# A change to a kernel

A Trainium2 kernel in Tile for eight cores. Each change is traced through the code before it is run; then its result is given, and at the end why.

## The inputs

From the reference program:

~~~python
D_MODEL = 1024
BATCH = 1
SEQ = 512
DEPTH = 2
CHUNK = 64
HEAD_DIM = 64
A_HEADS = 8
A_LEFT_CHUNKS = 8
A_BAND = (A_LEFT_CHUNKS + 1) * CHUNK
REL_CLIP = 128
A_WIDTH = A_HEADS * HEAD_DIM
B_HEADS = 8
B_KV_HEADS = 2
B_WINDOW = 128
B_LEFT_CHUNKS = B_WINDOW // CHUNK - 1
B_BAND = (B_LEFT_CHUNKS + 1) * CHUNK
B_WIDTH = B_HEADS * HEAD_DIM
B_KV_WIDTH = B_KV_HEADS * HEAD_DIM
N_BRANCHES = 2
IN_COLS = 3 * A_WIDTH + B_WIDTH + 2 * B_KV_WIDTH + N_BRANCHES * D_MODEL
D_FF = 2816
N_EXPERTS = 8
TOP_K = 2
D_FF_EXPERT = 1408
N_DENSE = (DEPTH + 1) // 2
N_MOE = DEPTH // 2
EPS = 1e-6
NEG_INF = -1e30
kernel_name = "hybrid_chunk_relpos_swa_sink_moe"
_drawn_inputs = setup_float32
def setup_float32(seed: int = 0) -> dict:
    key = jax.random.key(0)
    ks = jax.random.split(key, 20)
    def nrm(k, shape, scale):
        return jax.random.normal(k, shape, jnp.float32) * scale
    return {
        "x": nrm(ks[0], (BATCH, SEQ, D_MODEL), 1.0),
        "norm_mix": 1.0 + nrm(ks[1], (DEPTH, D_MODEL), 0.05),
        "w_in": nrm(ks[2], (DEPTH, D_MODEL, IN_COLS), D_MODEL ** -0.5),
        "b_gate": nrm(ks[3], (DEPTH, N_BRANCHES * D_MODEL), 0.1),
        "rel_bias": nrm(ks[4], (DEPTH, A_HEADS, 2 * REL_CLIP + 1), 0.1),
        "sinks": nrm(ks[5], (DEPTH, B_HEADS), 0.5),
        "w_branch_a": nrm(ks[6], (DEPTH, A_WIDTH, D_MODEL), A_WIDTH ** -0.5),
        "w_branch_b": nrm(ks[7], (DEPTH, B_WIDTH, D_MODEL), B_WIDTH ** -0.5),
        "w_out": nrm(ks[8], (DEPTH, D_MODEL, D_MODEL), D_MODEL ** -0.5),
        "norm_ffn": 1.0 + nrm(ks[9], (DEPTH, D_MODEL), 0.05),
        "ffn_w_gate": nrm(ks[10], (N_DENSE, D_MODEL, D_FF), D_MODEL ** -0.5),
        "ffn_w_up": nrm(ks[11], (N_DENSE, D_MODEL, D_FF), D_MODEL ** -0.5),
        "ffn_w_down": nrm(ks[12], (N_DENSE, D_FF, D_MODEL), D_FF ** -0.5),
        "w_router": nrm(ks[13], (N_MOE, D_MODEL, N_EXPERTS), D_MODEL ** -0.5),
        "moe_w_gate": nrm(ks[14], (N_MOE, N_EXPERTS, D_MODEL, D_FF_EXPERT), D_MODEL ** -0.5),
        "moe_w_up": nrm(ks[15], (N_MOE, N_EXPERTS, D_MODEL, D_FF_EXPERT), D_MODEL ** -0.5),
        "moe_w_down": nrm(ks[16], (N_MOE, N_EXPERTS, D_FF_EXPERT, D_MODEL), D_FF_EXPERT ** -0.5),
        "norm_final": 1.0 + nrm(ks[17], (D_MODEL,), 0.05),
    }
def setup_float32(seed=0):
    import zlib
    import numpy as np
    out = dict(_drawn_inputs(seed))
    spreads = {}
    factors = {'b_gate': 3.989, 'rel_bias': 2.921, 'sinks': 3.804}
    for name, (base, spread) in spreads.items():
        noise = np.random.default_rng([zlib.crc32(name.encode()), seed]).standard_normal(out[name].shape)
        drawn = base * np.exp(spread * noise) if base else spread * noise
        out[name] = __import__('jax').numpy.asarray(drawn.astype(out[name].dtype))
    for name, factor in factors.items():
        out[name] = (out[name] * factor).astype(out[name].dtype)
    return out
def setup_inputs():
    return {k: jnp.asarray(v).astype(jnp.bfloat16) for k, v in setup_float32(0).items()}
~~~

## The kernel

This version passes the check below. Lines that stand in the diff are not repeated here, as marked.

~~~python
from concourse import mybir, bass
from concourse.masks import make_identity
from concourse.kernels.custom_comms.mesh import tile_mesh_allgather_device, tile_mesh_alltoall_device
BF = mybir.dt.bfloat16
F16 = mybir.dt.float16
F32 = mybir.dt.float32
ACT = mybir.ActivationFunctionType
OP = mybir.AluOpType
AX = mybir.AxisListType
G = [list(range(8))]
W8 = ("core_a", "core_b", "hbm")
C = 160
EPS = 1e-6
NEG = -1e30
def input_shard_spec():
    return {
        "x": (None, W8, None),
        "rel_bias": (None, W8, None),
        "sinks": (None, W8),
        "ffn_w_gate": (None, None, W8),
        "ffn_w_up": (None, None, W8),
        "ffn_w_down": (None, W8, None),
        "moe_w_gate": (None, W8, None, None),
        "moe_w_up": (None, W8, None, None),
        "moe_w_down": (None, W8, None, None),
    }
def kernel(tc, ins, outs):
    nc = tc.nc
    pe, dve, act, pool, sp = nc.tensor, nc.vector, nc.scalar, nc.gpsimd, nc.sync
    with tc.sbuf_pool(name="wts", bufs=1) as wp, tc.sbuf_pool(name="cst", bufs=1) as cp, \
            tc.sbuf_pool(name="wrk", bufs=1) as sb, tc.psum_pool(name="ps", bufs=8) as pp, \
# ... lines 32 to 40 stand in the diff
        act.dma_start(out=gstg[32:40], in_=ins["norm_final"].rearrange("(k p) -> k p", p=128))
        sp.dma_start(out=gstg[40:44], in_=ins["b_gate"].rearrange("l (b r) -> (l b) r", b=2)[:, bass.ds(pid * 128, 128)])
        wqk, wv, wgt, wab, wo = [], [], [], [], []
        NOSYNC = mybir.DependencyInfo(mybir.DependencyClass.NoSync, mybir.DependencyReason.DATA)
        SYNC = mybir.DependencyInfo(mybir.DependencyClass.Sync, mybir.DependencyReason.DATA)
        hist = []
# ... lines 47 to 54 stand in the diff
                tc.add_manual_dep(d.ins, anchor[0].ins.name, SYNC, reason="window")
                anchor[0] = None
            hist.append(d)
        def load_qkv(l):
            wqk.append(wp.tile([128, 8, 256], BF, name=f"wqk{l}", tag="wqk"))
            wv.append(wp.tile([128, 8, 128], BF, name=f"wv{l}", tag="wv"))
            win = ins["w_in"][l].rearrange("(k p) c -> p k c", p=128)
            for t, c0, src in (
                (wqk[l], 0, pid * 64), (wqk[l], 64, pid * 64 + 1536),
                (wqk[l], 128, pid * 64 + 512), (wqk[l], 192, (pid // 4) * 64 + 2048),
                (wv[l], 0, pid * 64 + 1024), (wv[l], 64, (pid // 4) * 64 + 2176),
            ):
                ld(t[:, :, c0:c0 + 64], win[:, :, bass.ds(src, 64)])
        def load_g(l):
            wgt.append(wp.tile([128, 8, 256], BF, name=f"wgt{l}", tag="wgt"))
            win = ins["w_in"][l].rearrange("(k p) c -> p k c", p=128)
            for b in range(2):
                for h in range(2):
                    ld(wgt[l][:, 4 * h:4 * h + 4, b * 128:(b + 1) * 128], win[:, 4 * h:4 * h + 4, bass.ds(pid * 128 + (2304 + b * 1024), 128)])
        def load_ab(l):
            wab.append(wp.tile([128, 8, 1024], BF, name=f"wab{l}", tag="wab"))
# ... lines 76 to 103 stand in the diff
            for f in range(0, 11, 2):
# ... lines 105 to 131 stand in the diff
        for l in range(2):
            dve.tensor_copy(extt[:, l, 257:384], rbt[:, l, 256:257].to_broadcast([1, 127]))
            dve.tensor_copy(crow[:, l], rbt[:, l, 256:257].to_broadcast([1, 128]))
        act.dma_start(out=ext[:].rearrange("l c -> (l c)").unsqueeze(0), in_=extt[:].rearrange("o l c -> o (l c)"))
        dT = cp.tile([128, 2, 256], BF, name="dT")
        with nc.allow_non_contiguous_dma(reason="toeplitz"):
            e = ext[:]
            src = bass.AP(tensor=e.tensor, offset=e.offset + 1, ap=[[1, 128], [384, 2], [1, 256]])
            act.dma_start(out=dT[:], in_=src)
        for l in range(2):
            dve.memset(dT[0:64, l, 0:64], NEG)
# ... lines 143 to 149 stand in the diff
        slope = cp.tile([128, 1], F32, name="slope")
        pidv = dve.partition_id()
        dve.tensor_copy(slope[:], sl8[:, bass.ds(pidv, 1)])
        bB = []
        for l in range(2):
            t = cp.tile([128, 193], BF, name=f"bB{l}")
            dve.tensor_scalar(t[:, 0:192], it2[:], slope[:], None, OP.mult)
            dve.memset(t[0:64, 128:192], NEG)
# ... lines 158 to 164 stand in the diff
        pool.iota(iop[:], [[1, 128]], base=0, channel_multiplier=-1, allow_small_or_imprecise_dtypes=True)
        ltri = cp.tile([128, 128], BF, name="ltri")
        dve.tensor_scalar(ltri[:], iop[:], 0.0, None, OP.is_gt)
        iof = cp.tile([128, 128], F32, name="iof")
        pool.iota(iof[:], [[1, 128]], base=-127, channel_multiplier=1, allow_small_or_imprecise_dtypes=True)
        jdb = cp.tile([128, 128], BF, name="jdb")
# ... lines 171 to 238 stand in the diff
                     (1, 3): (3, 0), (1, 0): (3, 193), (1, 2): (4, 0), (1, 1): (4, 193)}
            seen = set()
            def bias_mm(bk, c0, n, lhsT, rhs):
# ... lines 242 to 280 stand in the diff
            act.activation(qT[:], qps[:], ACT.Copy, scale=0.125)
            dve.tensor_copy(kT[:], kps[:])
            act.copy(vT[:], vps_[:])
            for hd, i in order:
                bk, c0, n, nn, k0 = SB[(hd, i)]
                p0 = 64 * hd
                pe.matmul(bk[:, c0:c0 + n], qT[p0:p0 + 64, 128 * i:128 * i + 128], kT[p0:p0 + 64, k0:k0 + n], start=False, stop=True, skip_group_check=True)
            v = sb.tile([128, 4, 128], F16, name="v")
            vps = psum((128, 4, 128), F16)
            for t in range(4):
# ... lines 291 to 311 stand in the diff
                dve.tensor_reduce(nmx[:], bk[:, c0:c0 + nn], AX.X, OP.max, negate=True)
                P = sb.tile([128, 512], F16, name="P", bufs=4)
                sm = sb.tile([128, 1], F32, name="sm", bufs=8)
                e = act.activation(P[:, 0:nn], bk[:, c0:c0 + nn], ACT.Exp, bias=nmx[:], accum_out=sm[:])
# ... lines 316 to 322 stand in the diff
                pt = psum()
                PT = sb.tile([128, 512], F16, name="PT", bufs=3)
                blocks = []
                if hd == 1 and i > 0:
                    pe.matmul(pt[64:128, 0:128], P[:, 0:64], dg[:], start=True, stop=True, skip_group_check=True)
                    pe.matmul(pt[:, 128:256], P[:, 64:192], dg[:], start=True, stop=True, skip_group_check=True)
                    if eng is act:
                        act.copy(PT[64:128, 0:128], pt[64:128, 0:128])
                        act.copy(PT[:, 128:256], pt[:, 128:256])
                    else:
                        dve.tensor_copy(PT[64:128, 0:128], pt[64:128, 0:128])
                        dve.tensor_copy(PT[:, 128:256], pt[:, 128:256])
                    blocks = [(i - 1, 64, 0), (i, 0, 128)]
                else:
                    for j in range(n // 128):
                        pe.matmul(pt[:, j * 128:(j + 1) * 128], P[:, j * 128:(j + 1) * 128], dg[:], start=True, stop=True, skip_group_check=True)
                        blocks.append((j, 0, j * 128))
                    if eng is act:
                        act.copy(PT[:, 0:n], pt[:, 0:n])
                    else:
                        dve.tensor_copy(PT[:, 0:n], pt[:, 0:n])
                return PT, blocks
            def pv(hd, i, PT, blocks):
                p0 = 64 * hd
                for x_, (vt, r0, c) in enumerate(blocks):
# ... lines 348 to 379 stand in the diff
                dve.scalar_tensor_tensor(t1[:], gg[:, 4 * c:4 * c + 4, 1], 1.0, psb[:], OP.add, OP.mult)
# ... lines 381 to 394 stand in the diff
                    for k in range(4):
                        for j in range(4):
                            pe.matmul(po[jh][:, j], wo[l][:, 4 * c + k, (4 * jh + j) * 128:(4 * jh + j + 1) * 128], mT[c][:, k],
                                      start=(c == 0 and k == 0 and j == 0), stop=(c == 1 and k == 3), skip_group_check=True)
            xn = []
            for c in range(2):
# ... lines 401 to 466 stand in the diff
        i8 = sb.tile([64, 8], mybir.dt.uint32, name="i8")
        dve.max_with_indices(m8[:], i8[:], lg[:])
# ... lines 469 to 480 stand in the diff
        dve.tensor_scalar(cb2[:], ite[:], i8f[:, 1:2], w2[:, 1:2], OP.is_equal, OP.mult)
        cb = sb.tile([64, 8], F32, name="cb")
# ... lines 483 to 488 stand in the diff
        msh = sb.tile([128, 4], BF, name="msh")
        dve.memset(msh[:, 0:1], 0.0)
        dve.tensor_copy(msh[:, 1:2], mk[:, 0:1])
        dve.tensor_tensor(msh[:, 2:3], msh[:, 1:2], mk[:, 1:2], OP.add)
        dve.tensor_tensor(msh[:, 3:4], msh[:, 2:3], mk[:, 2:3], OP.add)
        pps = psum((128, 4))
        pe.matmul(pps[:], ltri[:], mk[:], start=True, stop=False)
        pe.matmul(pps[:], ones[:], msh[:], start=False, stop=True)
        posm = sb.tile([128, 4], F32, name="posm")
        dve.scalar_tensor_tensor(posm[:], mk[:], -1000.0, pps[:], OP.mult, OP.add)
        S = sb.tile([128, 4, 256], F16, name="S")
# ... lines 500 to 505 stand in the diff
            for k in range(k0, k0 + kn):
                for a in range(4):
                    m = pe.matmul(ps[:, k - k0], hG[k // 4][:, a, (k % 4) * 128:(k % 4 + 1) * 128], S[:, a, 0:C], start=(a == 0), stop=(a == 3))
                    first = first or m
            if k0 % 4 == 0:
                dve.tensor_copy(hg[:, k0:k0 + kn], ps[:])
            else:
                act.copy(hg[:, k0:k0 + kn], ps[:])
        anchor[0] = first
        md = load_md()
        dgw = sb.tile([128, 4, 128], F16, name="dgw")
        for a in range(4):
            dve.tensor_scalar(dgw[:, a], idh[:], cwv[:, a:a + 1], None, OP.mult)
        STw = sb.tile([128, 2, 512], F16, name="STw")
        for s in range(2):
            ps = psum()
# ... lines 522 to 528 stand in the diff
            for b, w in ((0, mg), (1, mu)):
# ... lines 530 to 537 stand in the diff
            for f in range(11):
                pe.matmul(ps[:], aM[:, f, 0:128], md[:, f, h * 512:(h + 1) * 512], start=(f == 0), stop=(f == 10))
            if h == 0:
                dve.tensor_copy(ys[:, 0:512], ps[:])
            else:
                act.copy(ys[:, 512:1024], ps[:])
        ys2 = sb.tile([128, 512], F16, name="ys2")
        ps4 = [psum() for _ in range(4)]
        for f2 in range(6):
            for h in range(2):
                for fp in range(2):
                    f = 2 * f2 + fp
                    if f < 11:
                        g = 2 * h + fp
                        pe.matmul(ps4[g][32 * g:32 * g + 32], aM[:, f, 128:160], md[:, f, h * 512:(h + 1) * 512], start=(f < 2), stop=(f >= 9), skip_group_check=True)
        for g in range(4):
            if g % 2:
                dve.tensor_copy(ys2[32 * g:32 * g + 32], ps4[g][32 * g:32 * g + 32])
            else:
                act.copy(ys2[32 * g:32 * g + 32], ps4[g][32 * g:32 * g + 32])
        def partm(j, ps):
            h = j // 4
# ... lines 560 to 573 stand in the diff
            sp.dma_start(out=ov[h], in_=og[64 * h:64 * h + 64])
~~~

## The check

Each version is built for the chip and then run in the instruction-level simulator with its race detector on. The run must end, and the outputs must be finite and agree with the reference within bounds. A version can fail by a data race, a semaphore race, a deadlock, NaN or inf, wrong values, a read of memory that it has not written, or a refusal by the build. The simulator fills memory that was never written with NaN and refuses most reads of bytes that still belong to an earlier tile. Tile gives a tile its slot at its first write; tiles of one tag take their slots in the order in which the code first writes them, while other ready work may be reordered; a deadlock over slots is found when the kernel is built.

## Change 1, to the kernel above

~~~diff
--- before.py
+++ after.py
@@ -32,9 +32,11 @@
             tc.tile_pool(name="dr", bufs=1, space=bass.MemoryType.DRAM) as dp:
         def psum(shape=(128, 512), dt=F32):
             return pp.tile(list(shape), dt, name="ps", tag="ps")
+        LNEXP = "natural_log_exp_and_others"
+        pid = sp.partition_id()
         xs = cp.tile([64, 1024], BF, name="xs")
-        sp.dma_start(out=xs[:], in_=ins["x"][0])
-        pid = sp.partition_id()
+        act.dma_start(out=xs[:], in_=ins["x"][0])
+        act.preload_act_table_set(LNEXP)
         gstg = cp.tile([44, 128], BF, name="gstg")
         act.dma_start(out=gstg[0:16], in_=ins["norm_mix"].rearrange("l (k p) -> (l k) p", p=128))
         act.dma_start(out=gstg[16:32], in_=ins["norm_ffn"].rearrange("l (k p) -> (l k) p", p=128))
@@ -47,8 +49,8 @@
         anchor = [None]
         def ld(out, in_):
             d = sp.dma_start(out=out, in_=in_)
-            if len(hist) >= 2:
-                tc.add_manual_dep(d.ins, hist[-2].ins.name, SYNC, reason="pace")
+            if len(hist) >= 3:
+                tc.add_manual_dep(d.ins, hist[-3].ins.name, SYNC, reason="pace")
             if hist:
                 tc.add_manual_dep(d.ins, hist[-1].ins.name, NOSYNC, reason="order")
             if anchor[0] is not None:
@@ -76,28 +78,30 @@
             for h in range(4):
                 for b, n in ((0, "w_branch_a"), (1, "w_branch_b")):
                     ld(wab[l][64 * b:64 * b + 64, 2 * h:2 * h + 2], ins[n][l].rearrange("(r p) d -> p r d", p=64)[:, 2 * h:2 * h + 2])
-        def load_o(l):
-            wo.append(wp.tile([128, 8, 1024], BF, name=f"wo{l}", tag="wo"))
-            for h in range(4):
-                ld(wo[l][:, 2 * h:2 * h + 2], ins["w_out"][l].rearrange("(k p) d -> p k d", p=128)[:, 2 * h:2 * h + 2])
-        def load_ffn():
-            ffw = wp.tile([128, 11 * 1024], BF, name="ffw", tag="ffmd")
-            fg = ffw[:, 0:2816].rearrange("p (k c) -> p k c", k=8)
-            fu = ffw[:, 2816:5632].rearrange("p (k c) -> p k c", k=8)
-            fd = ffw[:, 5632:8704].rearrange("p (k c) -> p k c", k=3)
+        def load_o(l, hs):
+            if len(wo) <= l:
+                wo.append(wp.tile([128, 8, 1024], BF, name=f"wo{l}", tag="wo"))
+            for h in hs:
+                ld(wo[l][:, h:h + 1], ins["w_out"][l].rearrange("(k p) d -> p k d", p=128)[:, h:h + 1])
+        ffw = wp.tile([128, 11 * 1024], BF, name="ffw", tag="ffmd")
+        fg = ffw[:, 0:2816].rearrange("p (k c) -> p k c", k=8)
+        fu = ffw[:, 2816:5632].rearrange("p (k c) -> p k c", k=8)
+        fd = ffw[:, 5632:8704].rearrange("p (k c) -> p k c", k=3)
+        def load_fgu():
             for h in range(2):
                 for t, n in ((fg, "ffn_w_gate"), (fu, "ffn_w_up")):
                     ld(t[:, 4 * h:4 * h + 4], ins[n][0].rearrange("(k p) c -> p k c", p=128)[:, 4 * h:4 * h + 4])
-            ld(fd[:, 0:2], ins["ffn_w_down"][0, 0:256].rearrange("(f p) d -> p f d", p=128))
+        def load_fd():
+            ld(fd[:, 0:1], ins["ffn_w_down"][0, 0:128].rearrange("(f p) d -> p f d", p=128))
+            ld(fd[:, 1:2], ins["ffn_w_down"][0, 128:256].rearrange("(f p) d -> p f d", p=128))
             ld(fd[0:96, 2], ins["ffn_w_down"][0, 256:352])
-            return fg, fu, fd
-        moew = {}
+        mg = wp.tile([128, 8, 1408], BF, name="mg")
+        mu = wp.tile([128, 8, 1408], BF, name="mu")
         def load_gu(ch):
-            for n, t in (("moe_w_gate", "mg"), ("moe_w_up", "mu")):
-                if t not in moew:
-                    moew[t] = wp.tile([128, 8, 1408], BF, name=t)
+            for n, t in (("moe_w_gate", mg), ("moe_w_up", mu)):
                 a, b = ((0, 256), (256, 512), (512, 768), (768, 1024), (1024, 1408))[ch]
-                ld(moew[t][:, :, a:b], ins[n][0, 0].rearrange("(k p) c -> p k c", p=128)[:, :, a:b])
+                for h in range(2):
+                    ld(t[:, 4 * h:4 * h + 4, a:b], ins[n][0, 0].rearrange("(k p) c -> p k c", p=128)[:, 4 * h:4 * h + 4, a:b])
         def load_md():
             md = wp.tile([128, 11, 1024], BF, name="md", tag="ffmd")
             mdv = ins["moe_w_down"][0, 0].rearrange("(k p) c -> p k c", p=128)
@@ -105,27 +109,93 @@
                 ld(md[:, f:f + 2], mdv[:, f:f + 2]) if f < 10 else ld(md[:, 10:11], mdv[:, 10:11])
             return md
         load_qkv(0)
+        idb = cp.tile([128, 128], BF, name="idb")
+        make_identity(nc, idb[:])
+        ones = cp.tile([128, 128], BF, name="ones")
+        dve.memset(ones[:], 1.0)
+        epst = cp.tile([128, 1], F32, name="epst")
+        dve.memset(epst[:], EPS)
+        wz = cp.tile([128, 512], BF, name="wz")
+        dve.memset(wz[:], 0.0)
+        def warm(n, cols=512):
+            if n:
+                ps = psum()
+                for _ in range(n):
+                    pe.matmul(ps[:, 0:cols], ones[:], wz[:, 0:cols], start=True, stop=True, skip_group_check=True)
+        xT = [sb.tile([128, 4, 64], F32, name=f"xT{c}", bufs=2) for c in range(2)]
+        xps = psum((128, 8, 64), BF)
+        for k in range(8):
+            pe.transpose(xps[:, k], xs[:, k * 128:(k + 1) * 128], idb[0:64, 0:64])
+        for c in range(2):
+            dve.tensor_copy(xT[c][:], xps[:, 4 * c:4 * c + 4])
+        gps = psum((128, 44), BF)
+        pe.transpose(gps[:], gstg[:], idb[0:44, 0:44])
+        gn = cp.tile([128, 44], F32, name="gn")
+        dve.tensor_copy(gn[:], gps[:])
+        bh = cp.tile([128, 4], F32, name="bh")
+        dve.tensor_scalar(bh[:], gps[:, 40:44], 0.5, None, OP.mult)
+        def rms(xh, gi, tok=False, w=(0, 0, 0)):
+            warm(w[0])
+            ps = psum((128, 64))
+            xg, sqs = [], []
+            for c in range(2):
+                sq = sb.tile([128, 4, 64], BF, name="sq", bufs=2)
+                act.activation(sq[:], xh[c][:], ACT.Square)
+                sqs.append(sq)
+                for k in range(4):
+                    pe.matmul(ps[:], ones[:], sq[:, k], start=(c == 0 and k == 0), stop=(c == 1 and k == 3))
+                warm(w[1 + c])
+            ln = sb.tile([128, 64], F32, name="ln")
+            act.activation(ln[:], ps[:], ACT.Ln, bias=epst[:], scale=1.0 / 1024)
+            rb = sb.tile([128, 64], F32, name="rb")
+            last = act.activation(rb[:], ln[:], ACT.Exp, scale=-0.5)
+            for c in range(2):
+                t = sb.tile([128, 4, 64], F32, name="xg", bufs=2)
+                dve.tensor_tensor(t[:], xh[c][:], gn[:, gi * 8 + 4 * c:gi * 8 + 4 * c + 4].unsqueeze(2).to_broadcast([128, 4, 64]), OP.mult)
+                xg.append(t)
+            hT = [sb.tile([128, 4, 64], F16, name="hT", bufs=2) for c in range(2)]
+            for c in range(4):
+                dve.tensor_tensor(hT[c // 2][:, 2 * (c % 2):2 * (c % 2) + 2], xg[c // 2][:, 2 * (c % 2):2 * (c % 2) + 2], rb[:].unsqueeze(1).to_broadcast([128, 2, 64]), OP.mult)
+            if not tok:
+                return hT, last
+            p1 = psum((64, 1))
+            for c in range(2):
+                for k in range(4):
+                    pe.matmul(p1[:], sqs[c][:, k], ones[:, 0:1], start=(c == 0 and k == 0), stop=(c == 1 and k == 3))
+            l1 = sb.tile([64, 1], F32, name="l1")
+            act.activation(l1[:], p1[:], ACT.Ln, bias=epst[0:64], scale=1.0 / 1024)
+            r1 = sb.tile([64, 1], F32, name="r1")
+            act.activation(r1[:], l1[:], ACT.Exp, scale=-0.5)
+            return hT, last, xg, r1
+        def xchg(pairs, pat, a2a=False, sizes=None):
+            with tc.collective(replica_groups=G, shared_outs=[p[0] for p in pairs], sems=len(pairs)) as cc:
+                for i, p in enumerate(pairs):
+                    d, s_ = p[0], p[1]
+                    kw = {"rearrange" if a2a else "repeat": pat}
+                    inc = cc.remote_dma_broadcast_einops(d, s_, remote_sem=cc.sems[i], sizes=sizes, **kw)
+                    cc.wait_inc(cc.sems[i], inc, acquire=[d])
+        def gather_h(hT):
+            hAt = sb.tile([128, 4, 8, 2, 64], F16, name="hA")
+            hA = [hAt[:, c] for c in range(4)]
+            xchg([(hA[c].rearrange("p r k t -> p r (k t)"), hT[c // 2][:, 2 * (c % 2):2 * (c % 2) + 2].rearrange("p k t -> p (k t)")) for c in range(4)], "R p f -> S p R f")
+            return hA
+        def r8(ap):
+            return ap.rearrange("p (r t) -> p r t", r=8)
+        def table(name, after):
+            pl = act.preload_act_table_set(name)
+            tc.add_manual_dep(pl.ins, after.ins.name, NOSYNC, reason="table")
+        hT, e_ = rms(xT, 0)
+        table("exp_and_others", e_)
+        hA0 = gather_h(hT)
         rbt = cp.tile([1, 2, 257], BF, name="rbt")
         act.dma_start(out=rbt[:], in_=ins["rel_bias"].rearrange("l o c -> o l c"))
         ext = dp.tile([2, 384], BF, name="ext")
         snk = cp.tile([128, 2], BF, name="snk")
         act.dma_start(out=snk[:], in_=ins["sinks"].rearrange("l o -> o l").to_broadcast([128, 2]))
-        wr = cp.tile([128, 8, 8], BF, name="wr")
-        act.dma_start(out=wr[:], in_=ins["w_router"][0].rearrange("(k p) e -> p k e", p=128))
-        idb = cp.tile([128, 128], BF, name="idb")
-        make_identity(nc, idb[:])
         idh = cp.tile([128, 128], F16, name="idh")
         dve.tensor_copy(idh[:], idb[:])
-        idf = cp.tile([64, 64], F32, name="idf")
-        dve.tensor_copy(idf[:], idb[0:64, 0:64])
-        onf = cp.tile([64, 128], F32, name="onf")
-        dve.memset(onf[:], 1.0)
-        ones = cp.tile([128, 128], BF, name="ones")
-        dve.memset(ones[:], 1.0)
         onesr = cp.tile([1, 256], BF, name="onesr")
         dve.memset(onesr[:], 1.0)
-        mhalf = cp.tile([64, 1], F32, name="mhalf")
-        dve.memset(mhalf[:], -0.5)
         crow = cp.tile([1, 2, 128], BF, name="crow")
         extt = cp.tile([1, 2, 384], BF, name="extt")
         dve.tensor_copy(extt[:, :, 0:257], rbt[:])
@@ -143,7 +213,8 @@
         it = cp.tile([128, 192], F32, name="it")
         pool.iota(it[:], [[-1, 192]], base=64, channel_multiplier=1, allow_small_or_imprecise_dtypes=True)
         it2 = cp.tile([128, 192], F32, name="it2")
-        act.activation(it2[:], it[:], ACT.Abs)
+        dve.tensor_scalar(it2[:], it[:], -1.0, None, OP.mult)
+        dve.tensor_tensor(it2[:], it2[:], it[:], OP.max)
         sl8 = cp.tile([128, 8], F32, name="sl8")
         for h in range(8):
             dve.memset(sl8[:, h:h + 1], -(2.0 ** -(h + 1)))
@@ -158,7 +229,7 @@
             dve.memset(t[64:128, 0:64], NEG)
             dve.tensor_copy(t[:, 192:193], snk[:, l:l + 1])
             bB.append(t)
-        itc = cp.tile([128, 256], F32, name="itc")
+        itc = cp.tile([128, 256], F16, name="itc")
         pool.iota(itc[:, 0:128], [[1, 128]], base=-1000, channel_multiplier=0, allow_small_or_imprecise_dtypes=True)
         pool.iota(itc[:, 128:256].rearrange("p (g c) -> p g c", g=4), [[0, 4], [1, 32]], base=-872, channel_multiplier=0, allow_small_or_imprecise_dtypes=True)
         iop = cp.tile([128, 128], F32, name="iop")
@@ -171,68 +242,7 @@
         dve.tensor_scalar(jdb[:], iof[:], 0.0, None, OP.is_equal)
         ite = cp.tile([64, 8], F32, name="ite")
         pool.iota(ite[:], [[1, 8]], base=0, channel_multiplier=0, allow_small_or_imprecise_dtypes=True)
-        wr32 = cp.tile([128, 8, 8], F32, name="wr32")
-        dve.tensor_copy(wr32[:], wr[:])
-        gps = psum((128, 44), BF)
-        pe.transpose(gps[:], gstg[:], idb[0:44, 0:44])
-        gn = cp.tile([128, 44], F32, name="gn")
-        dve.tensor_copy(gn[:], gps[:])
-        bh = cp.tile([128, 4], F32, name="bh")
-        dve.tensor_scalar(bh[:], gps[:, 40:44], 0.5, None, OP.mult)
-        xT = [sb.tile([128, 4, 64], F32, name=f"xT{c}", bufs=2) for c in range(2)]
-        xps = psum((128, 8, 64), BF)
-        for k in range(8):
-            pe.transpose(xps[:, k], xs[:, k * 128:(k + 1) * 128], idb[0:64, 0:64])
-        for c in range(2):
-            dve.tensor_copy(xT[c][:], xps[:, 4 * c:4 * c + 4])
-        def rms(xh, gi, f32=False):
-            ps = psum((64, 1))
-            xg = []
-            for c in range(2):
-                sq = sb.tile([128, 4, 64], BF, name="sq", bufs=2)
-                act.activation(sq[:], xh[c][:], ACT.Square)
-                for k in range(4):
-                    pe.matmul(ps[:], sq[:, k], ones[:, 0:1], start=(c == 0 and k == 0), stop=(c == 1 and k == 3))
-            ms = sb.tile([64, 1], F32, name="ms")
-            dve.tensor_scalar(ms[:], ps[:], 1.0 / 1024, EPS, OP.mult, OP.add)
-            for c in range(2):
-                t = sb.tile([128, 4, 64], F32, name="xg", bufs=2)
-                dve.tensor_tensor(t[:], xh[c][:], gn[:, gi * 8 + 4 * c:gi * 8 + 4 * c + 4].unsqueeze(2).to_broadcast([128, 4, 64]), OP.mult)
-                xg.append(t)
-            rstd = sb.tile([64, 1], F32, name="rstd")
-            pool.tensor_tensor(rstd[:], ms[:], mhalf[:], OP.pow)
-            dgr = sb.tile([64, 64], F32, name="dgr")
-            dve.tensor_scalar(dgr[:], idf[:], rstd[:], None, OP.mult)
-            rps = psum((128, 64))
-            pe.matmul(rps[:], onf[:], dgr[:], start=True, stop=True)
-            rb = rps[:].unsqueeze(1).to_broadcast([128, 4, 64])
-            hT, h32 = [], []
-            for c in range(2):
-                h = sb.tile([128, 4, 64], F16, name="hT", bufs=2)
-                dve.tensor_tensor(h[:], xg[c][:], rb, OP.mult)
-                hT.append(h)
-            if not f32:
-                return hT
-            for c in range(2):
-                h = sb.tile([128, 4, 64], F32, name="h32", bufs=2)
-                dve.tensor_tensor(h[:], xg[c][:], rb, OP.mult)
-                h32.append(h)
-            return hT, h32
-        def xchg(pairs, pat, a2a=False, sizes=None):
-            with tc.collective(replica_groups=G, shared_outs=[d for d, _ in pairs], sems=len(pairs)) as cc:
-                for i, (d, s_) in enumerate(pairs):
-                    kw = {"rearrange": pat} if a2a else {"repeat": pat}
-                    inc = cc.remote_dma_broadcast_einops(d, s_, remote_sem=cc.sems[i], sizes=sizes, **kw)
-                    cc.wait_inc(cc.sems[i], inc, acquire=[d])
-        def gather_h(hT):
-            hA = [sb.tile([128, 8, 4, 64], F16, name=f"hA{c}") for c in range(2)]
-            xchg([(hA[c][:].rearrange("p r k t -> p r (k t)"), hT[c][:].rearrange("p k t -> p (k t)")) for c in range(2)], "R p f -> S p R f")
-            return hA
-        def r8(ap):
-            return ap.rearrange("p (r t) -> p r t", r=8)
-        def mixer(l, xT):
-            hT = rms(xT, l)
-            hA = gather_h(hT)
+        def mixer(l, xT, hA):
             SB = {}
             bank = [psum() for _ in range(5)]
             place = {(0, 3): (0, 0), (0, 2): (1, 0), (0, 0): (1, 384), (0, 1): (2, 0),
@@ -242,39 +252,35 @@
                 pe.matmul(bank[bk][:, c0:c0 + n], lhsT, rhs, start=bk not in seen, stop=False, skip_group_check=True)
                 seen.add(bk)
             order = [(0, 3), (1, 3), (0, 2), (1, 2), (0, 1), (1, 1), (0, 0), (1, 0)]
-            for hd, i in order:
-                bk, c0 = place[(hd, i)]
-                if hd == 0:
-                    n = 128 * (i + 1)
-                    if i >= 2:
-                        bias_mm(bk, c0, 128 * (i - 1), crow[:, l], onesr[:, 0:128 * (i - 1)])
-                    if i >= 1:
-                        bias_mm(bk, c0 + 128 * (i - 1), 128, dT[:, l, 128:256], jdb[:])
-                    bias_mm(bk, c0 + 128 * i, 128, dT[:, l, 0:128], jdb[:])
-                    SB[(hd, i)] = (bank[bk], c0, n, n, 0)
-                else:
-                    n = 128 if i == 0 else 192
-                    bias_mm(bk, c0, n + 1, idb[:], bB[l][:, 192 - n:193])
-                    SB[(hd, i)] = (bank[bk], c0, n, n + 1, 0 if i == 0 else 128 * i - 64)
+            def biases():
+                for hd, i in order:
+                    bk, c0 = place[(hd, i)]
+                    if hd == 0:
+                        n = 128 * (i + 1)
+                        if i >= 2:
+                            bias_mm(bk, c0, 128 * (i - 1), crow[:, l], onesr[:, 0:128 * (i - 1)])
+                        if i >= 1:
+                            bias_mm(bk, c0 + 128 * (i - 1), 128, dT[:, l, 128:256], jdb[:])
+                        bias_mm(bk, c0 + 128 * i, 128, dT[:, l, 0:128], jdb[:])
+                        SB[(hd, i)] = (bank[bk], c0, n, n, 0)
+                    else:
+                        n = 128 if i == 0 else 192
+                        bias_mm(bk, c0, n + 1, idb[:], bB[l][:, 192 - n:193])
+                        SB[(hd, i)] = (bank[bk], c0, n, n + 1, 0 if i == 0 else 128 * i - 64)
+            if l == 1:
+                biases()
             qps, kps, vps_ = psum(), psum(), psum()
-            first = None
-            for c in range(2):
+            for c in range(4):
                 for ps, w in ((qps, wqk[l][:, :, 0:128]), (kps, wqk[l][:, :, 128:256]), (vps_, wv[l][:, :, 0:128])):
-                    for k in range(4):
-                        m = pe.matmul(r8(ps[:]), w[:, 4 * c + k], hA[c][:, :, k], start=(c == 0 and k == 0), stop=(c == 1 and k == 3))
-                        if first is None:
-                            first = m
-            anchor[0] = first
+                    for k in range(2):
+                        m = pe.matmul(r8(ps[:]), w[:, 2 * c + k], hA[c][:, :, k], start=(c == 0 and k == 0), stop=(c == 3 and k == 1))
+                if c == 3:
+                    anchor[0] = m
+            load_g(l)
+            load_ab(l)
+            load_o(l, range(0, 4))
             if l == 0:
-                load_g(0)
-                load_ab(0)
-                load_o(0)
-            else:
-                load_g(1)
-                load_ab(1)
-                load_o(1)
-                load_gu(0)
-                load_gu(1)
+                biases()
             qT = sb.tile([128, 512], F16, name="qT")
             kT = sb.tile([128, 512], F16, name="kT")
             vT = sb.tile([128, 512], F16, name="vT")
@@ -291,21 +297,18 @@
                 pe.transpose(vps[:, t], vT[:, t * 128:(t + 1) * 128], idh[:])
             act.copy(v[:], vps[:])
             gT = sb.tile([128, 8, 2, 64], F16, name="gT")
-            gps = []
-            for b in range(2):
-                ps = psum()
-                for c in range(2):
-                    for k in range(4):
-                        pe.matmul(r8(ps[:]), wgt[l][:, 4 * c + k, b * 128:(b + 1) * 128], hA[c][:, :, k], start=(c == 0 and k == 0), stop=(c == 1 and k == 3))
-                gps.append(ps)
             gg = sb.tile([128, 8, 2, 64], F16, name="gg")
-            def gate_out():
-                for b in range(2):
-                    act.activation(gT[:, :, b], r8(gps[b][:]), ACT.Tanh, bias=bh[:, 2 * l + b:2 * l + b + 1], scale=0.5)
-                xchg([(gg[:].rearrange("p r b t -> p r (b t)"), gT[:].rearrange("p r b t -> p r (b t)"))], "R P S F -> S P R F", a2a=True)
+            gps = [None, None]
+            def gate_mm(z):
+                b, c = z // 4, z % 4
+                if c == 0:
+                    gps[b] = psum()
+                for k in range(2):
+                    pe.matmul(r8(gps[b][:]), wgt[l][:, 2 * c + k, b * 128:(b + 1) * 128], hA[c][:, :, k], start=(c == 0 and k == 0), stop=(c == 3 and k == 1))
+            def gate_act(b):
+                return act.activation(gT[:, :, b], r8(gps[b][:]), ACT.Tanh, bias=bh[:, 2 * l + b:2 * l + b + 1], scale=0.5)
             yps = psum()
             y = sb.tile([128, 8, 64], F16, name="y")
-            PTs = {}
             def soft(hd, i):
                 bk, c0, n, nn, k0 = SB[(hd, i)]
                 nmx = sb.tile([128, 1], F32, name="nmx", bufs=8)
@@ -316,7 +319,7 @@
                 rs = sb.tile([128, 1], F32, name="rs", bufs=8)
                 dve.reciprocal(rs[:], sm[:])
                 dg = sb.tile([128, 128], F16, name="dg", bufs=4)
-                dve.tensor_scalar(dg[:], idh[:], rs[:], None, OP.mult)
+                pool.tensor_scalar(dg[:], idh[:], rs[:], None, OP.mult)
                 return P, dg, e
             def trans(hd, i, P, dg, eng):
                 bk, c0, n, nn, k0 = SB[(hd, i)]
@@ -348,32 +351,37 @@
                     pe.matmul(yps[p0:p0 + 64, 128 * i:128 * i + 128], v[r0:128, vt, p0:p0 + 64], PT[r0:128, c:c + 128],
                               start=(x_ == 0), stop=(x_ == len(blocks) - 1), skip_group_check=True)
                 if hd == 1:
-                    dve.tensor_copy(y[:, 2 * i:2 * i + 2].rearrange("p s t -> p (s t)"), yps[:, 128 * i:128 * i + 128])
+                    return dve.tensor_copy(y[:, 2 * i:2 * i + 2].rearrange("p s t -> p (s t)"), yps[:, 128 * i:128 * i + 128])
             st, tr = {}, {}
-            last = None
             for z in range(len(order) + 2):
                 if z < len(order):
                     st[z] = soft(*order[z])
-                    last = st[z][2]
-                if z == 3:
-                    gate_out()
+                    gate_mm(z)
+                if z == 5:
+                    gate_act(0)
                 if 1 <= z <= len(order):
                     tr[z - 1] = trans(*order[z - 1], st[z - 1][0], st[z - 1][1], act if (z % 2) else dve)
+                if z == 8:
+                    g_ = gate_act(1)
                 if z >= 2:
-                    pv(*order[z - 2], *tr[z - 2])
-            pl = act.preload_act_table(ACT.Silu)
-            tc.add_manual_dep(pl.ins, last.ins.name, NOSYNC, reason="table")
+                    yl = pv(*order[z - 2], *tr[z - 2])
+            table(LNEXP, g_)
             yg = sb.tile([128, 8, 64], F16, name="yg")
-            xchg([(yg[:], y[:])], "R P S F -> S P R F", a2a=True)
+            xchg([(yg[:], y[:]), (gg[:].rearrange("p r b t -> p r (b t)"), gT[:].rearrange("p r b t -> p r (b t)"))], "R P S F -> S P R F", a2a=True)
+            anchor[0] = yl
+            load_o(l, range(4, 8))
+            if l == 0:
+                load_fgu()
+            else:
+                load_gu(3)
+                load_gu(4)
             mT = []
-            first = None
             for c in range(2):
                 psa, psb = psum((128, 4, 64)), psum((128, 4, 64))
                 for j in range(4):
                     for r in range(8):
                         for b, ps in ((0, psa), (1, psb)):
-                            m = pe.matmul(ps[:, j], wab[l][64 * b:64 * b + 64, r, (4 * c + j) * 128:(4 * c + j + 1) * 128], yg[64 * b:64 * b + 64, r], start=(r == 0), stop=(r == 7))
-                            first = first or m
+                            pe.matmul(ps[:, j], wab[l][64 * b:64 * b + 64, r, (4 * c + j) * 128:(4 * c + j + 1) * 128], yg[64 * b:64 * b + 64, r], start=(r == 0), stop=(r == 7))
                 t0 = sb.tile([128, 4, 64], F32, name="t0", bufs=2)
                 t1 = sb.tile([128, 4, 64], F32, name="t1", bufs=2)
                 dve.scalar_tensor_tensor(t0[:], gg[:, 4 * c:4 * c + 4, 0], 1.0, psa[:], OP.add, OP.mult)
@@ -381,14 +389,6 @@
                 m_ = sb.tile([128, 4, 64], F16, name="mT", bufs=2)
                 dve.tensor_tensor(m_[:], t0[:], t1[:], OP.add)
                 mT.append(m_)
-            anchor[0] = first
-            ret = None
-            if l == 0:
-                ret = load_ffn()
-            else:
-                load_gu(2)
-                load_gu(3)
-                load_gu(4)
             po = [psum((128, 4, 64)) for _ in range(2)]
             for c in range(2):
                 for jh in range(2):
@@ -401,66 +401,69 @@
                 x_ = sb.tile([128, 4, 64], F32, name=f"xT{c}", bufs=2)
                 dve.scalar_tensor_tensor(x_[:], po[c][:], 0.5, xT[c][:], OP.mult, OP.add)
                 xn.append(x_)
-            return xn, ret
+            return xn
+        CH = ((0, 4), (4, 2), (6, 2))
         def scatter_sum(part, xT):
-            snd = [sb.tile([128, 8, 4, 64], F16, name=f"snd{c}") for c in range(2)]
-            rc = [sb.tile([128, 8, 256], F16, name=f"rc{c}") for c in range(2)]
-            for j in range(8):
-                ps = psum()
-                part(j, ps)
-                dst, srcp = snd[j // 4][:, :, j % 4], ps[:].rearrange("p (s t) -> p s t", s=8)
-                if j % 2 == 0:
-                    act.copy(dst, srcp)
-                else:
-                    dve.tensor_copy(dst, srcp)
-            xchg([(rc[c][:], snd[c][:].rearrange("p s j t -> p s (j t)")) for c in range(2)], "R P S F -> S P R F", a2a=True)
-            xn = []
-            for c in range(2):
-                ps = psum((128, 4, 64))
+            snd = [sb.tile([128, 8, n, 64], F16, name=f"snd{c}") for c, (j0, n) in enumerate(CH)]
+            rc = [sb.tile([128, 8, n * 64], F16, name=f"rc{c}") for c, (j0, n) in enumerate(CH)]
+            for c, (j0, n) in enumerate(CH):
+                for j in range(j0, j0 + n):
+                    ps = psum()
+                    part(j, ps)
+                    dst, srcp = snd[c][:, :, j - j0], ps[:].rearrange("p (s t) -> p s t", s=8)
+                    if j % 2 == 0:
+                        act.copy(dst, srcp)
+                    else:
+                        dve.tensor_copy(dst, srcp)
+            xchg([(rc[c][:], snd[c][:].rearrange("p s j t -> p s (j t)")) for c in range(len(CH))], "R P S F -> S P R F", a2a=True)
+            xn = [sb.tile([128, 4, 64], F32, name=f"xT{c}", bufs=2) for c in range(2)]
+            for c, (j0, n) in enumerate(CH):
+                ps = psum((128, n, 64))
                 for r in range(8):
                     pe.matmul(ps[:].rearrange("p k t -> p (k t)"), idh[:], rc[c][:, r], start=(r == 0), stop=(r == 7))
-                x_ = sb.tile([128, 4, 64], F32, name=f"xT{c}", bufs=2)
-                dve.tensor_tensor(x_[:], ps[:], xT[c][:], OP.add)
-                xn.append(x_)
+                a = j0 % 4
+                dve.tensor_tensor(xn[j0 // 4][:, a:a + n], ps[:], xT[j0 // 4][:, a:a + n], OP.add)
             return xn
-        xT, (fg, fu, fd) = mixer(0, xT)
-        hT = rms(xT, 2)
+        xT = mixer(0, xT, hA0)
+        wr = cp.tile([128, 8, 8], BF, name="wr")
+        ld(wr[:], ins["w_router"][0].rearrange("(k p) e -> p k e", p=128))
+        wr32 = cp.tile([128, 8, 8], F32, name="wr32")
+        hT, e_ = rms(xT, 2, w=(2, 2, 2))
+        table("silu_and_others", e_)
         hA = gather_h(hT)
+        warm(6)
         aT = sb.tile([128, 3, 512], F16, name="aT")
         FT = ((0, 128), (1, 128), (2, 96))
         pgu = {(f, b): psum() for f, m in FT for b in range(2)}
-        first = None
-        for c in range(2):
+        for c in range(4):
             for f, m in FT:
                 for b, w in ((0, fg), (1, fu)):
-                    for k in range(4):
-                        mm = pe.matmul(r8(pgu[f, b][0:m]), w[:, 4 * c + k, f * 128:f * 128 + m], hA[c][:, :, k], start=(c == 0 and k == 0), stop=(c == 1 and k == 3))
-                        first = first or mm
-        anchor[0] = first
+                    for k in range(2):
+                        mm = pe.matmul(r8(pgu[f, b][0:m]), w[:, 2 * c + k, f * 128:f * 128 + m], hA[c][:, :, k], start=(c == 0 and k == 0), stop=(c == 3 and k == 1))
+            if c == 2:
+                anchor[0] = mm
+        load_fd()
         load_qkv(1)
+        load_gu(0)
+        load_gu(1)
         for f, m in FT:
             sg = sb.tile([128, 512], F16, name="sg", bufs=2)
             a_ = act.activation(sg[0:m], pgu[f, 0][0:m], ACT.Silu)
             dve.tensor_tensor(aT[0:m, f], pgu[f, 1][0:m], sg[0:m], OP.mult)
-        pl = act.preload_act_table(ACT.Exp)
-        tc.add_manual_dep(pl.ins, a_.ins.name, NOSYNC, reason="table")
+        table(LNEXP, a_)
+        dve.tensor_copy(wr32[:], wr[:])
         def part(j, ps):
             for f, m in FT:
                 pe.matmul(ps[:], fd[0:m, f, j * 128:(j + 1) * 128], aT[0:m, f], start=(f == 0), stop=(f == 2))
         xT = scatter_sum(part, xT)
-        xT, _ = mixer(1, xT)
-        hT, h32 = rms(xT, 3, f32=True)
-        htk = [sb.tile([64, 512], F16, name=f"htk{c}") for c in range(2)]
-        for c in range(2):
-            hps = psum((64, 512), F16)
-            for k in range(4):
-                pe.transpose(hps[:, k * 128:(k + 1) * 128], hT[c][:, k], idh[:])
-            act.copy(htk[c][:], hps[:])
-        hG = [sb.tile([128, 4, 512], F16, name=f"hA{c}") for c in range(2)]
-        xchg([(hG[c][:], htk[c][:]) for c in range(2)], "R (a b) f -> S (R b) a f", sizes={"b": 16, "a": 4})
+        hT, e_ = rms(xT, 1, w=(0, 2, 2))
+        table("exp_and_others", e_)
+        hA = gather_h(hT)
+        xT = mixer(1, xT, hA)
+        hT, e_, xg, r1 = rms(xT, 3, tok=True, w=(2, 2, 0))
         lps = psum((64, 8))
         for k in range(8):
-            pe.matmul(lps[:], h32[k // 4][:, k % 4], wr32[:, k], start=(k == 0), stop=(k == 7))
+            pe.matmul(lps[:], xg[k // 4][:, k % 4], wr32[:, k], start=(k == 0), stop=(k == 7))
         lg = sb.tile([64, 8], F32, name="lg")
         dve.tensor_copy(lg[:], lps[:])
         m8 = sb.tile([64, 8], F32, name="m8")
@@ -469,12 +472,15 @@
         i8f = sb.tile([64, 8], F32, name="i8f")
         dve.tensor_copy(i8f[:], i8[:])
         df = sb.tile([64, 1], F32, name="df")
-        dve.tensor_tensor(df[:], m8[:, 0:1], m8[:, 1:2], OP.subtract)
-        th = sb.tile([64, 1], F32, name="th")
-        act.activation(th[:], df[:], ACT.Tanh, scale=0.5)
+        dve.tensor_tensor(df[:], m8[:, 1:2], m8[:, 0:1], OP.subtract)
         w2 = sb.tile([64, 2], F32, name="w2")
-        dve.tensor_scalar(w2[:, 0:1], th[:], 0.5, 0.5, OP.mult, OP.add)
-        dve.tensor_scalar(w2[:, 1:2], th[:], -0.5, 0.5, OP.mult, OP.add)
+        ex = sb.tile([64, 1], F32, name="ex")
+        e_ = act.activation(ex[:], df[:], ACT.Exp, scale=r1[:])
+        table("silu_and_others", e_)
+        den = sb.tile([64, 1], F32, name="den")
+        dve.tensor_scalar(den[:], ex[:], 1.0, None, OP.add)
+        dve.reciprocal(w2[:, 0:1], den[:])
+        dve.tensor_tensor(w2[:, 1:2], ex[:], w2[:, 0:1], OP.mult)
         cb1 = sb.tile([64, 8], F32, name="cb1")
         dve.tensor_scalar(cb1[:], ite[:], i8f[:, 0:1], w2[:, 0:1], OP.is_equal, OP.mult)
         cb2 = sb.tile([64, 8], F32, name="cb2")
@@ -483,6 +489,17 @@
         dve.tensor_tensor(cb[:], cb1[:], cb2[:], OP.add)
         cw = sb.tile([128, 4, 1], F32, name="cw")
         xchg([(cw[:], cb[:].unsqueeze(2))], "R (a b) S f -> S (R b) a f", a2a=True, sizes={"b": 16, "a": 4})
+        htk = [sb.tile([64, 512], F16, name=f"htk{c}") for c in range(2)]
+        for c in range(2):
+            hps = psum((64, 512), F16)
+            for k in range(4):
+                pe.transpose(hps[:, k * 128:(k + 1) * 128], hT[c][:, k], idh[:])
+            if c:
+                act.copy(htk[c][:], hps[:])
+            else:
+                dve.tensor_copy(htk[c][:], hps[:])
+        hG = [sb.tile([128, 4, 512], F16, name=f"hG{c}", tag=("rc0", "snd0")[c]) for c in range(2)]
+        xchg([(hG[c][:], htk[c][:]) for c in range(2)], "R (a b) f -> S (R b) a f", sizes={"b": 16, "a": 4})
         mk = sb.tile([128, 4], BF, name="mk")
         cwv = cw[:].rearrange("p a o -> p (a o)")
         dve.tensor_scalar(mk[:], cwv, 0.0, None, OP.is_gt)
@@ -500,6 +517,7 @@
         for a in range(4):
             dve.tensor_scalar(S[:, a], itc[:], posm[:, a:a + 1], None, OP.is_equal)
         hg = sb.tile([128, 8, C], F16, name="hg")
+        warm(8)
         first = None
         for k0, kn in ((0, 2), (2, 2), (4, 2), (6, 2)):
             ps = psum((128, 2, C))
@@ -522,7 +540,6 @@
             for a in range(4):
                 pe.matmul(ps[:, a * 128:(a + 1) * 128], S[:, a, s * 128:s * 128 + 128], dgw[:, a], start=True, stop=True, skip_group_check=True)
             dve.tensor_copy(STw[:, s].rearrange("p (s a b) -> p a s b", a=4, b=16), ps[:].rearrange("p (a s b) -> p a s b", a=4, b=16))
-        mg, mu = moew["mg"], moew["mu"]
         aM = sb.tile([128, 11, C], F16, name="aM")
         for f in range(11):
             ps = psum((128, 2, C))
@@ -530,8 +547,9 @@
                 for k in range(8):
                     pe.matmul(ps[:, b], w[:, k, f * 128:(f + 1) * 128], hg[:, k], start=(k == 0), stop=(k == 7))
             sg = sb.tile([128, 512], F16, name="sg", bufs=2)
-            act.activation(sg[:, 0:C], ps[:, 0], ACT.Silu)
+            a_ = act.activation(sg[:, 0:C], ps[:, 0], ACT.Silu)
             dve.tensor_tensor(aM[:, f], ps[:, 1], sg[:, 0:C], OP.mult)
+        table(LNEXP, a_)
         ys = sb.tile([128, 1024], F16, name="ys")
         for h in range(2):
             ps = psum()
@@ -560,14 +578,14 @@
             pe.matmul(ps[:], ys[:, j * 128:(j + 1) * 128], STw[:, 0], start=True, stop=False)
             pe.matmul(ps[:], ys2[64 * h:64 * h + 64, (j % 4) * 128:(j % 4 + 1) * 128], STw[64 * h:64 * h + 64, 1], start=False, stop=True)
         xT = scatter_sum(partm, xT)
-        fT = rms(xT, 4)
+        fT, _ = rms(xT, 4, w=(0, 2, 2))
         ops = psum((128, 512), F32)
         for k in range(8):
             h = k // 4
             pe.matmul(ops[64 * h:64 * h + 64, (k % 4) * 128:(k % 4 + 1) * 128], fT[k // 4][:, k % 4], idh[:], start=True, stop=True, skip_group_check=True)
         fo = sb.tile([128, 512], BF, name="fo")
         dve.tensor_copy(fo[:], ops[:])
-        og = sb.tile([128, 8, 512], BF, name="og", tag="hA0")
+        og = sb.tile([128, 8, 512], BF, name="og", tag="hA")
         xchg([(og[:], fo[:])], "R p f -> S p R f")
         ov = outs[0][0].rearrange("(r t) (h f) -> h t r f", r=8, h=2)
         for h in range(2):
~~~

### Trace

1. Hunks in the diff's order.
- Head: `pid` and the `xs` load move, and the ACT table set is preloaded.
- `ld`: pacing changes from `hist[-2]` to `hist[-3]`.
- Loaders: `load_o(l, hs)` works per block; `ffw`, `mg` and `mu` are allocated at the top; `load_ffn` splits into `load_fgu` and `load_fd`; `load_gu(ch)` issues halves.
- Early section: `warm`, a new `rms` using Ln/Exp, `gather_h` with one `hA` tile in four parts, `table`.
- Constants: `Abs` becomes DVE operations, `itc` becomes F16, and old constants go.
- Mixer: `biases()` is a function, qkv runs in four parts, gates are spread over z, the y and gate exchanges merge, and load calls move.
- `scatter_sum`: three parts through `CH`. FFN: load calls move.
- Router: unnormalised logits, `Exp` scaled by `r1`; `hG` takes tags `rc0` and `snd0`.
- MoE: `moew` goes. Tail: `og` takes tag `hA`.

2. New `rms`. Does the ones matmul give the right sum on all partitions? `pe.matmul(ps[:], ones[:], sq[:, k], ...)` contracts 128 partitions of [128,64], so each of the 128 output rows holds the column sums. Eight blocks accumulate, with start only at c=0, k=0. Ln of ps/1024+eps followed by Exp at -0.5 gives the reciprocal root. `epst` comes from `dve.memset(epst[:], EPS)` before any use. The `warm` matmuls between the halves go to another PSUM tile, hence another bank, so their start flag does not clear this group's bits: the Trainium skill's PSUM page confines the clear to the output's own 2 KiB bank. `ones` and `wz` are memset before `warm` runs.

3. `gather_h`. hAt is [128,4,8,2,64] F16, or 8192 bytes. Part c carries `hT[c // 2][:, 2 * (c % 2):...]`; for c=0 that is blocks 0,1, for c=2 blocks 4,5, for c=3 blocks 6,7. The readers take `w[:, 2 * c + k]` with `hA[c][:, :, k]`; at c=3, k=1 that is block 7. Start and stop fall at (0,0) and (3,1). `og` at 8×512×2 is also 8192 bytes. The indices agree.

4. PSUM slots in the mixer (8). Five bias banks plus qps, kps and vps_ make 8; the vps transpose then waits for one of the three copies, none of which needs it. In the loop, bank 0 ends at z=0, bank 2 at z=4, bank 4 at z=5, bank 1 at z=6, bank 3 at z=7. At z=2: banks 1-4, gps[0], yps and a pt are 7, with one more for the previous pt. At z=4: banks 1, 3, 4 plus gps[0], yps and gps[1] are 6 after bank 2 is done, leaving two for pt. `gate_act(0)` at z=5 frees gps[0]. For l=1 the biases come first, with the same total. In the FFN, six `pgu` tiles plus one passing warm tile fit. No cycle over slots shows.

5. Exchanges. The merged one sends y [128,8,64] and gT as [128,8,128], the same patterns as the two separate ones, one semaphore each by `cc.sems[i]`. `CH` covers j=0..3, 4..5 and 6..7; the receiving side writes `xn[j0 // 4][:, a:a + n]` with a=0, 0, 2, so both halves are filled. `hG` is 4×512×2 = 4096 bytes, the same as rc0 and snd0 (8×4×64×2 = 4096). `hG` is read by the gather matmuls before `partm` refills those tags.

6. Router. Scaling a token's logits by positive r1 keeps their order, so the indices stand. `df` is now second minus first; ex = exp(r1·df), w0 = 1/(1+ex), w1 = ex·w0, a two-way softmax. `wr32` is copied from `wr` before the logits. `itc` holds -1000 to -841 at most in magnitude below 2048, exact in F16. `pool.tensor_scalar(dg[:], idh[:], rs[:], ...)` has only SBUF operands, as the PSUM page requires of GpSimd.

7. Weights, call by call, since the load calls moved. `load_o` covers 0..3 after qkv and 4..7 after the y copy, for both l: complete. `load_fgu` runs in mixer 0 and `load_fd` after the FFN matmuls, with `fd[:, 0:1]`, `[:, 1:2]` and `[0:96, 2]`: complete. `load_qkv(1)`, `load_g(l)` and `load_ab(l)` are all called. `load_md` is unchanged.

8. `load_gu(ch)`. Is every one of ch=0..4 called? Before, mixer 1 held `load_gu(0)` and `load_gu(1)`, and the later block held `load_gu(2)`, `load_gu(3)`, `load_gu(4)`. Removed are all five. Added are `load_gu(0)` and `load_gu(1)` after `load_qkv(1)`, and `load_gu(3)` and `load_gu(4)` under `else` in the mixer. The first site in the mixer now reads `load_g(l)`, `load_ab(l)`, `load_o(l, range(0, 4))` and, for l=0, `biases()`. No `load_gu(2)` is left.

9. Does another call cover those columns? The tuple gives ch 1 as (256,512), ch 2 as (512,768), ch 3 as (768,1024). The half loop over h splits k only: `t[:, 4 * h:4 * h + 4, a:b]`. So columns 512 to 767 of `mg` and `mu` have no writer. `mg` and `mu` are single tiles with their own tags in a pool of `bufs=1`, so no earlier tile fills them.

10. The reader: `for f in range(11)` with `pe.matmul(ps[:, b], w[:, k, f * 128:(f + 1) * 128], hg[:, k], ...)`. f=0 reads 0..127, f=3 reads 384..511, f=4 reads 512..639 and f=5 reads 640..767; f=10 reads 1280..1407. The reads at f=4 and f=5, for both `mg` and `mu` and all eight k, take bytes no instruction wrote. This holds on every schedule, because no write exists to be ordered. The simulator holds NaN there; were it to run on, `aM[:, 4]` would be NaN and so would every output through `md`.

11. Remaining places. The changed anchors are matmuls or copies that precede their loads and do not depend on them: the last qkv matmul for `load_g`, `yl` for the late `load_o`, and the c=2 matmul for `load_fd`. Pacing over three DMAs adds no cycle. `mg` and `mu` are no longer taken from `moew`, and the names resolve at the top level. SBUF growth is small.

12. Weighing: steps 2 to 7 and 11 close. Step 8's lost `load_gu(2)` is certain and independent of timing. Its first effect is the read of unwritten weight columns at f=4; NaN in the output is only its consequence. The forecast is a failure by a read of memory never written, with a report as NaN as the near alternative.

Verdict before the run: it reads memory that it has not written, or goes out of bounds (chance of passing: 3 in 100).

### Result

The version read memory that it had not written, or went out of bounds.

~~~text
concourse.bass_interp.WorkerFailure: Worker process crashed during simulation: 1 (exit code 1), 2 (exit code 1), 3 (exit code 1), 4 (exit code 1), 5 (exit code 1), 6 (exit code 1), 7 (exit code 1), 8 (exit code 1)
Worker 1 raised RuntimeError: Attempt to read data for sbuf tensor mg_119 (id: 9) accessed memory that's uninitialized
(The other workers' errors are in this exception's `raised`, and on stderr.)
~~~

## Trying a fix

Steps 8 to 10 already name the fault: the message's `mg_119` is the `mg` tile, whose columns 512 to 767 have no writer since the change dropped `load_gu(2)`. A repair restores that call once, for layer 1, beside chunks 3 and 4, where the passing kernel had it.

~~~diff
--- before.py
+++ after.py
@@ -374,4 +374,5 @@
                 load_fgu()
             else:
+                load_gu(2)
                 load_gu(3)
                 load_gu(4)
~~~

Chunks 0 to 4 now cover columns 0 to 1407 of both `mg` and `mu`, in both halves of k, so the matmuls at f=4 and f=5 find written bytes. The four added DMAs need no new tile and no PSUM slot, and their pacing points only backwards. The remaining risk is a second fault after the read that stopped the run: `hG` in reused tags, the Ln/Exp norms, or accuracy at the outputs. Chance of passing: 90 in 100.

The patched version passed the check.

The run confirms that, with `load_gu(2)` back, every read finds written bytes and the outputs agree; the patched version was not run on a chip. The patch cures the fault and keeps the change's other moves. "where the passing kernel had it" holds for the neighbours only: there the three calls followed the branch matmuls, anchored on the first of them; here they precede them, queued behind `load_o(l, range(4, 8))`, whose first load takes the anchor `yl`. Another place would be after `load_gu(1)` (not run).

## Why change 1 failed

The code sets the rule: every column of `mg` and `mu` that a matmul reads needs a load, and each entry of the tuple in `load_gu(ch)` is the only source of its columns. Before the change `mixer(1)` held all five calls, 0 and 1 in one block and 2, 3 and 4 in another, which kept the columns complete. A chip would be harmed too: no instruction supplies these weights, so the matmuls would use whatever bytes lie there (not run).

The trace in hindsight. Steps 8 to 10 decided it and hold: the count of the `load_gu` calls, the check that no neighbouring chunk covers the gap, and the place of the first read. The result settles the one open choice in step 12, an unwritten read as against a NaN report: the simulator refused the read. Reaching simulation also means that the build found no deadlock over slots, as step 4 forecast. The failing run did not judge the values that the exchanges in steps 3 and 5 deliver; the patched version keeps them and passes. In step 11, "SBUF growth is small" was not added up in bytes and is wrong: the use falls. Tags `hA0` (8192 bytes, by `og`) and `hA1` (4096) become one `hA` of 8192, and the two `h32` buffers of 1024 bytes go, while the new tile `wz` takes 1024 and the three parts of `snd` and of `rc` take together what the two took before.

To carry over. When a change moves chunked weight loads between places, list every chunk index called before and after, and match the loaded column ranges against those the matmul loop reads.
